# A change to a kernel

A Trainium2 kernel in Tile for eight cores. Each change is traced through the code before it is run; then its result is given, and at the end why.

## The inputs

From the reference program:

~~~python
D_MODEL = 1024
BATCH = 1
SEQ = 256
DEPTH = 2
N_MIXERS = 2
N_A_LAYERS = (DEPTH + 1) // 2
N_B_LAYERS = DEPTH // 2
EPS = 1e-6
D_FF = ((8 * D_MODEL // 3 + 127) // 128) * 128
A_DK = 128
A_DV = 128
A_HEADS = D_MODEL // A_DK
A_CONV = 4
A_CHUNK = 64
B_HD = 64
B_HEADS = D_MODEL // B_HD
B_KV_HEADS = 4
B_WINDOW = 128
B_BLOCK = 128
kernel_name = "hybrid_gdn_swa_sink_macaron"
_drawn_inputs = setup_float32
def setup_float32(seed: int = 0) -> dict:
    key = jax.random.key(0)
    ks = iter(jax.random.split(key, 32))
    f32 = jnp.float32
    nrm = lambda shape, scale: jax.random.normal(next(ks), shape, f32) * scale
    gain = lambda shape: 1.0 + 0.02 * jax.random.normal(next(ks), shape, f32)
    D = D_MODEL
    a_in_cols = 2 * A_HEADS * A_DK + 2 * A_HEADS * A_DV + 2 * A_HEADS
    b_in_cols = (B_HEADS + 2 * B_KV_HEADS) * B_HD
    dt = jnp.exp(jax.random.uniform(next(ks), (N_A_LAYERS, A_HEADS), f32, np.log(1e-3), np.log(1e-1)))
    return {
        "x": jax.random.normal(next(ks), (BATCH, SEQ, D), f32),
        "ffn1_norm": gain((DEPTH, D)),
        "ffn1_w_gu": nrm((DEPTH, D, 2 * D_FF), D ** -0.5),
        "ffn1_w_down": nrm((DEPTH, D_FF, D), D_FF ** -0.5),
        "mix_norm": gain((DEPTH, D)),
        "ffn2_norm": gain((DEPTH, D)),
        "ffn2_w_gu": nrm((DEPTH, D, 2 * D_FF), D ** -0.5),
        "ffn2_w_down": nrm((DEPTH, D_FF, D), D_FF ** -0.5),
        "a_w_in": nrm((N_A_LAYERS, D, a_in_cols), D ** -0.5),
        "a_w_conv": nrm((N_A_LAYERS, A_CONV, 2 * A_HEADS * A_DK + A_HEADS * A_DV), A_CONV ** -0.5),
        "a_A_log": jnp.log(jax.random.uniform(next(ks), (N_A_LAYERS, A_HEADS), f32, 1.0, 16.0)),
        "a_dt_bias": dt + jnp.log(-jnp.expm1(-dt)),
        "a_out_norm": gain((N_A_LAYERS, A_DV)),
        "a_w_out": nrm((N_A_LAYERS, A_HEADS * A_DV, D), (A_HEADS * A_DV) ** -0.5),
        "b_w_in": nrm((N_B_LAYERS, D, b_in_cols), D ** -0.5),
        "b_b_in": nrm((N_B_LAYERS, b_in_cols), 0.02),
        "b_sinks": nrm((N_B_LAYERS, B_HEADS), 1.0),
        "b_w_out": nrm((N_B_LAYERS, B_HEADS * B_HD, D), (B_HEADS * B_HD) ** -0.5),
        "b_b_out": nrm((N_B_LAYERS, D), 0.02),
        "final_norm": gain((D,)),
    }
def setup_float32(seed=0):
    import zlib
    import numpy as np
    out = dict(_drawn_inputs(seed))
    spreads = {}
    factors = {'ffn1_norm': 4.236,
     'mix_norm': 2.841,
     'ffn2_norm': 5.599,
     'a_out_norm': 5.77,
     'b_b_in': 18.434,
     'b_sinks': 28.48,
     'b_b_out': 28.976,
     'final_norm': 8.025}
    for name, (base, spread) in spreads.items():
        noise = np.random.default_rng([zlib.crc32(name.encode()), seed]).standard_normal(out[name].shape)
        drawn = base * np.exp(spread * noise) if base else spread * noise
        out[name] = __import__('jax').numpy.asarray(drawn.astype(out[name].dtype))
    for name, factor in factors.items():
        out[name] = (out[name] * factor).astype(out[name].dtype)
    return out
def setup_inputs():
    return {k: jnp.asarray(v).astype(jnp.bfloat16) for k, v in setup_float32(0).items()}
~~~

## The kernel

This version passes the check below. Parts that the changes do not touch are left out, as marked.

~~~python
import numpy as np
import concourse.bass as bass
import concourse.tile as tile
from concourse import mybir
BF = mybir.dt.bfloat16
F32 = mybir.dt.float32
AF = mybir.ActivationFunctionType
OP = mybir.AluOpType
AX = mybir.AxisListType
G8 = [list(range(8))]
EIGHT = ("core_a", "core_b", "hbm")
NEG = -1.0e30
def input_shard_spec():
    return {
# ... lines 15 to 18 left out
        "a_w_out": (None, EIGHT, None),
        "b_w_out": (None, EIGHT, None),
        "a_A_log": (None, EIGHT),
        "a_dt_bias": (None, EIGHT),
        "b_sinks": (None, EIGHT),
        "b_b_out": (None, EIGHT),
    }
def _consts():
    i = np.arange(128)
    row, col = i[:, None], i[None, :]
    eye = (row == col).astype(np.float32)
# ... lines 30 to 32 left out
    f = [eye, upper, upper]
    f32 = np.concatenate(f, axis=1).astype(np.float32)
    b = [
        eye,
        0.5 * eye,
# ... lines 38 to 50 left out
class Clock:
    def __init__(self):
        self.on = False
        self.slots = {}
        self.reset(0.0, 0.0)
    def reset(self, pe, act):
        self.free = {"T": pe, "V": 0.0, "A": act, "P": 0.0}
        self.w = {}
        self.last = 0.0
        self.used = {}
        self.after = {}
    def slot(self, tag, bufs, name):
        l_ = self.slots.setdefault(tag, [None] * bufs)
        self.after[name] = self.used.get(l_[0], 0.0)
        self.slots[tag] = l_[1:] + [name]
# ... lines 66 to 68 left out
    def span(ap):
        o = ap.offset
        return o, o + sum(abs(s_) * (n_ - 1) for s_, n_ in list(ap.ap)[1:]) + 1
# ... lines 72 to 83 left out
    def op(self, eng, name, args, kw):
        isap = lambda v: hasattr(v, "tensor") and hasattr(v, "offset")
        args = list(args)
        out = kw["out"] if "out" in kw else args.pop(0)
        outs = [out] + [kw[k] for k in ("accum_out",) if kw.get(k) is not None]
        ins = [v for v in args + [v for k, v in kw.items() if k not in ("out", "accum_out")] if isap(v)]
# ... lines 90 to 92 left out
        if eng == "T":
            dur = n * 0.00052 * (4 if any(v.dtype == F32 for v in ins) else 1) + 0.004
        elif eng == "V":
            dur = 0.065 + 0.00095 * n
        elif eng == "A":
            dur = 0.09 + 0.00068 * n + 0.09 * (len(ins) + len(outs) - 2)
        else:
            dur = 0.51 if name == "tensor_tensor" else 0.15 + 0.0012 * n
        st = max([self.free[eng]] + [self.ready(v, eng) for v in ins])
        if eng == "T":
            st = max(st, self.after.get(out.tensor.name, 0.0) + 0.17)
        self.free[eng] = st + dur
        for o in outs + ins:
# ... lines 106 to 109 left out
        self.last = max(self.last, st + dur)
class Timed:
    def __init__(self, clk, eng):
        self.clk, self.eng = clk, eng
    def __getattr__(self, name):
# ... lines 115 to 117 left out
        def call(*args, **kw):
            r = f(*args, **kw)
            if self.clk.on:
                self.clk.op(self.clk.names[id(self.eng)], name, args, kw)
            return r
        return call
def kernel(tc, ins, outs):
# ... lines 125 to 129 left out
    cb_d = nc.inline_tensor(cb_np.astype(ml_dtypes.bfloat16), name="constb")
    clk = Clock()
    V, A, T, P = (Timed(clk, e_) for e_ in (nc.vector, nc.scalar, nc.tensor, nc.gpsimd))
    clk.names = {id(nc.vector): "V", id(nc.scalar): "A", id(nc.tensor): "T", id(nc.gpsimd): "P"}
    S = nc.sync
    with tc.sbuf_pool(name="const", bufs=1) as cp, \
            tc.sbuf_pool(name="work", bufs=2) as wp, \
            tc.psum_pool(name="ps", bufs=2) as pp:
        def ps(tag, shape=(128, 512), dt=F32, bufs=2):
            t_ = pp.tile(list(shape), dt, tag=tag, name=tag, bufs=bufs)
            clk.slot(tag, bufs, t_[:].tensor.name)
            return t_
        cnt = [0]
        def sb(shape, dt, name, bufs=2):
            return wp.tile(shape, dt, tag=name, name=name, bufs=bufs)
        pid = nc.sync.partition_id()
        kvo = (pid // 2) * 64
        xin = cp.tile([128, 2, 1024], BF, name="xin")
        cb = cp.tile([128, cb_np.shape[1]], BF, name="cb")
# ... lines 149 to 154 left out
        wao = cp.tile([128, 1024], BF, name="wao")
        wb = cp.tile([128, 8, 320], BF, name="wb")
        wbo = cp.tile([128, 1024], BF, name="wbo")
# ... lines 158 to 160 left out
        bv = cp.tile([128, 64], BF, name="bv")
        snk = cp.tile([128, 2], BF, name="snk")
        fnw = cp.tile([128, 128], BF, name="fnw")
        bsrc = ins["b_b_in"][0:1, :]
        gate = [None]
        def ld(out_, in_, eng=None):
            i = (eng or S).dma_start(out=out_, in_=in_)
            if gate[0] is not None:
                tc.add_manual_dep(i.ins, gate[0], mybir.DependencyInfo(mybir.DependencyClass.Sync, mybir.DependencyReason.DATA), reason="order loads behind a send")
            return i
        def load_gu_part(l, f, i):
            src = ins[f"ffn{f}_w_gu"][l].rearrange("(c p) (two f) -> p c two f", p=128, two=2)
            two, c = i // 2, 4 * (i % 2)
            ld(wgu[l, f][:, c:c + 4, two, :], src[:, c:c + 4, two, bass.ds(pid * 352, 352)])
        def load_gu(l, f, c0, c1):
            for i in range(4):
                load_gu_part(l, f, i)
        def load_wd(l, f):
            ld(wd[l, f][:, 0:2, :], ins[f"ffn{f}_w_down"][l, 0:256, :].rearrange("(k p) n -> p k n", p=128))
            ld(wd[l, f][:96, 2, :], ins[f"ffn{f}_w_down"][l, 256:352, :])
        asrc = ins["a_w_in"][0].rearrange("(c p) n -> p c n", p=128)
        def load_wa(s):
            ld(wa[:, :, s * 128:s * 128 + 128], asrc[:, :, bass.ds(pid * 128 + s * 1024, 128)])
        def load_ab():
            with nc.allow_non_contiguous_dma(reason="two gate columns"):
                for s in range(2):
                    ld(wa[:, :, 512 + s:513 + s], asrc[:, :, bass.ds(pid + 4096 + 8 * s, 1)])
        bws = ins["b_w_in"][0].rearrange("(c p) n -> p c n", p=128)
        A.dma_start(out=cb[:, 0:128], in_=cb_d[:, 0:128])
        A.dma_start(out=stack[0:8, :], in_=ins["ffn1_norm"][0:1, :].rearrange("l (c f) -> (l c) f", f=128))
        A.dma_start(out=xin[:, 0, :], in_=ins["x"][0, 0:128, :])
        A.dma_start(out=xin[:, 1, :], in_=ins["x"][0, 128:256, :])
        load_gu(0, 1, 0, 8)
        load_wd(0, 1)
        ld(stack[8:10, :], ins["mix_norm"][:, :])
        ld(xown[:], ins["x"][0].rearrange("(h p) f -> p h f", p=128)[:, :, bass.ds(pid * 128, 128)])
        ld(cb[:, 128:256], cb_d[:, 128:256])
        ld(stack[12:24, :], ins["a_w_conv"][0].rearrange("j (s f) -> (j s) f", s=3)[:, bass.ds(pid * 128, 128)])
        ld(stack[10:12, :], ins["ffn2_norm"][:, :])
        load_wa(1)
        ld(alog[:], ins["a_A_log"][0:1, :].to_broadcast([128, 1]))
        ld(adt[:], ins["a_dt_bias"][0:1, :].to_broadcast([128, 1]))
        load_wa(0)
        load_ab()
        ld(cf[:], cf_d[:])
        def small():
            ld(stack[24:25, :], ins["ffn1_norm"][1:2, bass.ds(pid * 128, 128)])
            ld(stack[25:26, :], ins["b_b_out"][0:1, :])
            ld(stack[26:27, :], bsrc[:, bass.ds(pid * 128, 128)])
            ld(stack[27:28, 0:64], bsrc[:, bass.ds(kvo + 1024, 64)])
            ld(stack[27:28, 64:128], bsrc[:, bass.ds(kvo + 1024, 64)])
        def load_plan(n):
# ... lines 213 to 232 stand in the diff
        def cfs(i):
            return cf[:, 128 * i:128 * i + 128]
        eye, eyeh, dU, dL = (cbs(i) for i in range(4))
        offm = [cbs(4 + i) for i in range(3)]
        bm, e16 = cbs(9), cb[:, 1280:1296]
        mprev, mcur = cb[:, 1296:1424], cb[:, 1424:1552]
# ... lines 239 to 263 left out
        with tc.collective(replica_groups=G8, shared_outs=shared, sems=6 * NSUB) as cc:
            sems = list(cc.sems)
            nex = [0]
            def sent():
                gate[0] = cc.last_trigger.ins.name
# ... lines 269 to 271 left out
            class Marks(dict):
                def __init__(self):
                    self.t = {}
                def __setitem__(self, k, v):
                    dict.__setitem__(self, k, v)
                    self.t[k] = clk.last + 0.1
            arr = Marks()
            class Banks:
# ... lines 280 to 287 stand in the diff
                    t = clk.ready(src[:], "D") + dt
                    clk.put(dst[:], t, "D")
                    arr[kind, s, h] = 1
                    arr.t[kind, s, h] = t + 0.1
            def a2a(src, s, h):
                sem = sems.pop(0)
                n = cc.remote_dma_broadcast_einops(a2a_dst[s][h][:], src[:], remote_sem=sem, rearrange="R p S t -> S p R t")
                cc.wait_inc(sem, n, acquire=[a2a_dst[s][h][:]])
                arrive("a2a", s, h, src, a2a_dst[s][h], 1.5)
                sent()
            def ag(src, s, h):
                sem = sems.pop(0)
                n = cc.remote_dma_broadcast_einops(ag_dst[s][h][:], src[:], remote_sem=sem, repeat="R p t -> S p R t")
                cc.wait_inc(sem, n, acquire=[ag_dst[s][h][:]])
                arrive("ag", s, h, src, ag_dst[s][h], 1.5)
                if s == 5:
                    sent()
            def ag_stat(src, s, h):
                sem = sems.pop(0)
# ... lines 307 to 311 left out
            with tc.manual_schedule(engines={E.PE, E.Pool, E.DVE, E.Activation}):
# ... lines 313 to 315 left out
                T.transpose(tp[:, 0:8], stack[0:8, :], eye[0:8, 0:8])
                V.tensor_copy(out=wt[:, 0:8], in_=tp[:, 0:8])
                for h in range(2):
# ... lines 319 to 322 left out
                    for q in range(2):
                        pt = ps("d", (128, 1024), BF)
                        for c in range(4):
                            T.transpose(pt[:, c * 128:(c + 1) * 128], xin[:, h, (4 * q + c) * 128:(4 * q + c + 1) * 128], eye)
                        V.tensor_tensor(out=t[:, 4 * q:4 * q + 4, :], in0=pt[:, 0:512].rearrange("p (c t) -> p c t", c=4),
                                        in1=wt[:, 4 * q:4 * q + 4].unsqueeze(2).to_broadcast([128, 4, 128]), op=OP.mult)
# ... lines 329 to 333 left out
                def late_small(part):
                    n0, n1 = ((8, 10), (10, 24), (24, 28))[part]
                    tp2 = ps("t", (128, 1024), BF)
                    T.transpose(tp2[:, 0:n1], stack[0:n1, :], eye[0:n1, 0:n1])
                    V.tensor_copy(out=wt[:, n0:n1], in_=tp2[:, n0:n1])
                    if part == 0:
                        pt = ps("t", (128, 1024), BF)
                        for h in range(2):
                            T.transpose(pt[:, h * 128:(h + 1) * 128], xown[:, h, :], eye)
                        for h in range(2):
                            V.tensor_copy(out=x32[h][:], in_=pt[:, h * 128:(h + 1) * 128])
                            V.tensor_scalar(out=x32w[h][:], in0=x32[h][:], scalar1=wt[:, 8:9], scalar2=None, op0=OP.mult)
# ... lines 346 to 353 left out
                def rr_row(h):
                    pc = ps("c", bufs=1)
                    T.matmul(pc[:, 0:128], lhsT=rs[h][:].to_broadcast([128, 128]), rhs=eyef, start=True, stop=True)
# ... lines 357 to 378 stand in the diff
                    pf = ps("f", bufs=1)
                    T.matmul(pf[:, 0:n], lhsT=eye, rhs=cb[:, 0:n], start=True, stop=True)
# ... lines 381 to 394 stand in the diff
                    if s > 0:
                        xT[h] = ag_dst[s - 1][h]
                    pg = pg_next.pop() if s == 0 and h == 1 else ps("f", bufs=1) if woven else ps("gu")
                    pa = ps("c", bufs=1) if woven else ps("t" if s == 0 else "gu")
                    parts = ((pa[:, 0:256], 0, 256), (pg[:, 352:448], 256, 352))
                    sg = sb([128, 352], F32, "sg")
                    hh = sb([128, 352], BF, "hh")
# ... lines 402 to 408 left out
                    def mul(i):
                        p_, c0, c1 = parts[i]
                        V.scalar_tensor_tensor(out=hh[:, c0:c1], in0=p_, scalar=rs[h][:], in1=sg[:, c0:c1], op0=OP.mult, op1=OP.mult)
                    if not woven:
# ... lines 413 to 421 stand in the diff
                                g_mm(c)
                        i_ = silu()
                        if h == 1:
                            gate[0] = i_.ins.name
# ... lines 426 to 431 left out
                        else:
                            late_small(0)
                            conv_diag()
                    elif woven:
                        for c in range(0, 8, 2):
                            yield TENSOR
                            g_mm(c)
                            g_mm(c + 1)
                        yield arr, (("st", s - 1, h),)
                        yield from stat_col(s - 1, h)
                        yield
                        silu()
                        for i in range(2):
                            for c in range(0, 8, 4 * i + 4):
                                yield TENSOR
# ... lines 447 to 450 left out
                        fronts.append((s, l, f, h, hh, None))
                        return
                    else:
                        for c in range(8):
                            if c == 4:
                                for _ in stat_col(s - 1, h):
                                    pass
                            g_mm(c)
                        silu()
                    if red is None:
                        red = reduce_other()
                    for i in range(2):
# ... lines 463 to 481 stand in the diff
                    if s == 0 and h == 1:
                        diag_of(2, V)
                        diag_of(1, A)
                    def mm(pd, c0, c1, k):
                        n = 128 if k < 2 else 96
                        if last:
                            T.matmul(pd[:, 0:(c1 - c0) * 128], lhsT=hT[0:n, k, :], rhs=d[0:n, k, c0 * 128:c1 * 128], start=k == 0, stop=k == 2)
                            return
                        for c in range(c0, c1):
# ... lines 491 to 496 stand in the diff
                def gamma(s, h, ident, fine=False):
                    pr = ps("t")
                    for r in range(8):
                        if r == 4:
                            yield
                        T.matmul(pr[:, 0:128], lhsT=ident, rhs=a2a_dst[s][h][:, r, :], start=r == 0, stop=r == 7)
                    wc = wt[:, WCOL[s]:WCOL[s] + 1]
                    xs = sb([128, 128], BF, "xs")
                    if fine:
                        yield
                    V.scalar_tensor_tensor(out=xs[:], in0=pr[:, 0:128], scalar=wc, in1=x32w[h][:], op0=OP.mult, op1=OP.add)
                    ag(xs, s, h)
                    yield
                    V.tensor_tensor(out=x32[h][:], in0=pr[:, 0:128], in1=x32[h][:], op=OP.add)
                    sq = sb([128, 128], BF, "sq")
                    if fine:
                        yield
                    A.activation(out=sq[:], in_=x32[h][:], func=AF.Square)
                    yield
                    T.matmul(pr[:, 128:129], lhsT=sq[:], rhs=onesb[:], start=True, stop=True)
                    st = sb([128, 1], F32, "st")
                    if fine:
                        yield
                    V.tensor_copy(out=st[:], in_=pr[:, 128:129])
                    ag_stat(st, s, h)
                    def prepare():
                        if s == 3:
                            V.tensor_scalar(out=x32[h][:], in0=x32[h][:], scalar1=wt[:, 25:26], scalar2=None, op0=OP.add)
                        if s < 4:
                            V.tensor_scalar(out=x32w[h][:], in0=x32[h][:], scalar1=wt[:, WCOL[s + 1]:WCOL[s + 1] + 1], scalar2=None, op0=OP.mult)
                    pend[h] = prepare
# ... lines 528 to 532 left out
                def diag_of(i, eng):
                    for j in range(4):
                        o_, w_ = diag[:, 4 * i + j, :], wth[:, 3 * j + (0, 2, 1)[i]:3 * j + (0, 2, 1)[i] + 1]
                        if eng is A:
                            A.activation(out=o_, in_=eye, func=AF.Copy, scale=w_)
                        else:
                            V.tensor_scalar(out=o_, in0=eye, scalar1=w_, scalar2=None, op0=OP.mult)
                def conv_diag():
                    late_small(1)
                    V.tensor_scalar(out=wth[:], in0=wt[:, 12:24], scalar1=0.5, scalar2=None, op0=OP.mult)
                    diag_of(0, A)
                def silu_table():
                    preload(AF.Silu)
                    clk.free["A"] += 1.28
                def gdn_setup():
                    run_pend()
# ... lines 549 to 551 left out
                def gdn(h, add):
# ... lines 553 to 582 left out
                    def gates():
# ... lines 584 to 607 left out
                        got["beta"] = 1
                        yield
# ... lines 610 to 615 stand in the diff
                        T.matmul(pG[:, 0:256], lhsT=gl.to_broadcast([128, 128]), rhs=cf[:, 128:384], start=False, stop=True, skip_group_check=True)
                        yield
# ... lines 618 to 621 left out
                        act(out=DD[:, 1, :], in_=pG[:, 128:256], func=AF.Exp, scale=-1.0, bias=Gc)
                        got["DD"] = 1
# ... lines 624 to 629 stand in the diff
                        else:
                            act(out=eG, in_=Gc, func=AF.Exp)
# ... lines 632 to 635 left out
                    def qvs():
                        yield got, ("rr",)
                        V.tensor_tensor(out=cbuf[:, 0:2, k_sl], in0=pq[:, 128:384].rearrange("p (a b) -> p a b", a=2),
# ... lines 639 to 644 stand in the diff
                        qvy = sb([128, 2, 128], F32, "qvy")
                        yield
# ... lines 647 to 652 stand in the diff
                        yield
                        P.tensor_scalar(out=ssq[:, 0:1], in0=ssq[:, 0:1], scalar1=1e-6, scalar2=None, op0=OP.add)
# ... lines 655 to 657 left out
                        if h == 1:
                            yield got, ("eG",)
# ... lines 660 to 665 stand in the diff
                            T.transpose(pt5[:, 128:256], qkn[:, 3, :], eye)
                        yield
# ... lines 668 to 673 stand in the diff
                            P.tensor_scalar(out=kdec[:], in0=qkn[:, 1, :], scalar1=kd, scalar2=None, op0=OP.mult)
# ... lines 675 to 689 stand in the diff
                                yield
                            T.matmul(pz[:, 0:128], lhsT=x_[:, c, :], rhs=wa[:, c, 384:512], start=c == 0, stop=c == 7)
                        yield
                        zg = sb([128, 128], F32, "zg")
                        act(out=zg[:], in_=pz[:, 0:128], func=AF.Tanh, scale=hrs)
# ... lines 695 to 700 stand in the diff
                        got["zgs"] = zgs
                        if h == 1:
                            yield got, ("DD", "v", "eG")
                            mixed["table"] = 1
                    def stats():
                        yield arr, (("st", 0, h),)
                        yield from stat_col(0, h)
                        got["rs"] = 1
                    def states():
# ... lines 710 to 720 stand in the diff
                    yield
                    pab = ps("t")
# ... lines 723 to 730 left out
                    for i in (0, 2):
                        for c in (0, 4):
                            proj(i, pq[:, 128 + 64 * i:256 + 64 * i], c, c + 4)
# ... lines 734 to 749 stand in the diff
                    yield
                    act(out=ky[:], in_=pck[:, 0:128], func=AF.Tanh)
# ... lines 752 to 757 stand in the diff
                    P.tensor_tensor(out=rqk[:, 1:2], in0=ssq[:, 1:2], in1=mhalf[:, 0:1], op=OP.pow)
                    yield
# ... lines 760 to 764 left out
                    T.transpose(pt2[:, 0:128], qkn[:, 1, :], eye)
                    T.transpose(pt2[:, 128:256], qkn[:, 2, :], eye)
# ... lines 767 to 778 left out
                    V.tensor_tensor(out=QQ[:].rearrange("p a b -> p (a b)"), in0=NN[:].rearrange("p a b -> p (a b)"), in1=cb[:, 256:512], op=OP.mult)
                    yield
                    Zc = None
                    for lev in range(4):
# ... lines 783 to 795 left out
                        if lev == 0:
                            V.tensor_tensor(out=Z2[:], in0=e16.unsqueeze(1).to_broadcast([128, 2, 16]), in1=pv_, op=OP.subtract)
# ... lines 798 to 802 left out
                    for i in range(2):
                        V.tensor_tensor(out=ZZ[:, i, :].rearrange("p (b j) -> p b j", b=8), in0=Zc[:, i, :].unsqueeze(1).to_broadcast([128, 8, 16]),
                                        in1=bm.rearrange("p (b j) -> p b j", b=8), op=OP.mult)
                    yield
                    for m in range(3):
# ... lines 808 to 811 left out
                        T.matmul(pn2[:, 0:nz], lhsT=eye, rhs=ZZ[:].rearrange("p a b -> p (a b)")[:, 0:nz], start=True, stop=False, skip_group_check=True)
# ... lines 813 to 852 left out
                    T.transpose(pt3[:, 0:128], og[:], eye)
# ... lines 854 to 857 left out
                    yield from out_proj(wao, ogT, 1, h)
                shared_got = Marks()
                mixed = Marks()
                def out_proj(wo, oT, s, h):
                    def mm(pd, c0, c1, k):
# ... lines 863 to 865 left out
                    yield from down(h, s, mm, 1, False)
                snkf = cp.tile([128, 2], F32, name="snkf")
                kTs, vts = [], []
                def swa_setup():
                    mixed.clear()
                    run_pend()
                    preload(AF.Exp)
                    V.tensor_copy(out=wb[:, :, 192:256], in_=wb[:, :, 128:192])
                    V.tensor_scalar(out=snkf[:], in0=snk[:], scalar1=8.0, scalar2=None, op0=OP.mult)
                def swa(h, add):
                    x_ = xT[h] = ag_dst[3][h]
                    pq = ps("gu")
                    def proj(i):
                        for c in range(8):
                            T.matmul(pq[:, i * 128:(i + 1) * 128], lhsT=wb[:, c, i * 128:(i + 1) * 128], rhs=x_[:, c, :], start=c == 0, stop=c == 7)
# ... lines 881 to 883 left out
                    def stats():
                        yield arr, (("st", 3, h),)
                        yield from stat_col(3, h)
                        got["rs"] = 1
                    def vs():
                        pv = ps("t")
                        for c in range(8):
                            T.matmul(pv[:, 0:64], lhsT=x_[:, c, :], rhs=wb[:, c, 256:320], start=c == 0, stop=c == 7)
                        yield got, ("rs",)
                        V.scalar_tensor_tensor(out=vt[:], in0=pv[:, 0:64], scalar=rs[h][:], in1=bv[:], op0=OP.mult, op1=OP.add)
# ... lines 894 to 905 left out
                    V.tensor_tensor(out=tmp[:], in0=pq[:, 0:256].rearrange("p (a b) -> p a b", a=2),
                                    in1=rr[:].unsqueeze(1).to_broadcast([128, 2, 128]), op=OP.mult)
# ... lines 908 to 915 left out
                    msk = cb[:, 1424:1552] if h == 0 else cb[:, 1296:1552]
                    for hd in range(2):
                        T.matmul(psc[hd][:, 0:nk], lhsT=eye, rhs=msk, start=True, stop=False, skip_group_check=True)
# ... lines 919 to 939 left out
                    if h == 1:
                        mixed["table"] = 1
# ... lines 942 to 950 left out
                    for hd in range(2):
                        pt4 = ps("t", (128, 1024), BF)
                        for bi in range(nb):
                            T.transpose(pt4[:, bi * 128:bi * 128 + 128], pn[:, hd, bi * 128:bi * 128 + 128], eye)
# ... lines 955 to 971 left out
                    yield from out_proj(wbo, oT, 4, h)
                def final(h):
# ... lines 974 to 984 left out
                    sem = sems.pop(0)
                    n = cc.remote_dma_broadcast_einops(sf_dst[h][:], sf[:], remote_sem=sem, repeat="R p t -> S p R t")
                    cc.wait_inc(sem, n, acquire=[sf_dst[h][:]])
                    ag(xs, 5, h)
# ... lines 989 to 1000 left out
                prev = None
# ... lines 1002 to 1015 stand in the diff
                def run_mix(s, fn, setup, l, f):
                    nonlocal prev
# ... lines 1018 to 1020 left out
                    def add(late, g):
                        num[0] += 1
                        chains.append([clk.last, late + bias[0], num[0], g, None])
# ... lines 1024 to 1029 stand in the diff
                    def front():
                        yield mixed, ("table",)
                        yield arr, (("ag", s, 0),)
# ... lines 1033 to 1038 stand in the diff
                            return c_[0]
                        if c_[4] is TENSOR:
                            return max(c_[0], clk.free["T"])
# ... lines 1042 to 1046 left out
                    clk.reset(0.0, 2.1)
                    clk.on = True
                    for key, t_ in ((("ag", s - 1, 0), 0.0), (("st", s - 1, 0), 0.4), (("a2a", s - 1, 1), 2.5)):
                        arr[key] = 1
                        arr.t[key] = t_
                    add(-0.3, reduce(s - 1, 1, prev(True)))
                    add(0.0, half(0))
# ... lines 1054 to 1065 stand in the diff
                        try:
                            ch[4] = next(ch[3])
                        except StopIteration:
                            chains.remove(ch)
# ... lines 1070 to 1075 stand in the diff
                run_ffn(2, 0, 2, woven=True)
                run_ffn(3, 1, 1)
                run_mix(4, swa, swa_setup, 1, 2)
                run_ffn(5, 1, 2, True, woven=True)
                final2(0)
                for _ in prev():
                    pass
                final2(1)
~~~

## The check

Each version is built for the chip and then run in the instruction-level simulator with its race detector on. The run must end, and the outputs must be finite and agree with the reference within bounds. A version can fail by a data race, a semaphore race, a deadlock, NaN or inf, wrong values, a read of memory that it has not written, or a refusal by the build. The simulator fills memory that was never written with NaN and refuses most reads of bytes that still belong to an earlier tile. Tile gives a tile its slot at its first write; tiles of one tag take their slots in the order in which the code first writes them, while other ready work may be reordered; a deadlock over slots is found when the kernel is built. The race detector takes semaphore waits and drains, with what follows from them, as order. Queue order serves between TensorE's matmuls and transposes, except in the row-tile case below; on another engine it does not order a compute instruction's write after an earlier compute instruction's read, whatever the distance. It also counts as data races, when nothing orders them, two engines on one PSUM bank and 32-partition quadrant, reads included; two matmuls from different row tiles of one tiling mode into one bank and quadrant; and two Pool instructions in which different Q7 cores both read or both write the same 16 partitions, the cores being counted from each operand's start partition. A wait on an engine's compute instruction covers its earlier compute instructions. Most reads of SBUF or PSUM bytes last written under another tensor's name are refused, padding included.

## Change 1, to the kernel above

~~~diff
--- before.py
+++ after.py
@@ -213,20 +213,17 @@
             plan = {
                 0: [lambda: ld(cb[:, 256:1296], cb_d[:, 256:1296])],
                 2: [lambda: load_wa(3), lambda: ld(aon[:], ins["a_out_norm"][0:1, :].to_broadcast([128, 128]))],
-                3: [lambda: ld(wao[:], ins["a_w_out"][0]), lambda: load_gu(0, 2, 0, 8), lambda: load_wd(0, 2), small, lambda: load_wd(1, 1)],
-                10: [lambda: ld(wbo[:], ins["b_w_out"][0]), lambda: ld(wb[:, :, 0:128], bws[:, :, bass.ds(pid * 128, 128)])],
-                9: [lambda: ld(wb[:, :, 128:192], bws[:, :, bass.ds(kvo + 1024, 64)]),
-                    lambda: ld(wb[:, :, 256:320], bws[:, :, bass.ds(kvo + 1280, 64)])],
-                11: [lambda: ld(bv[:], bsrc[:, bass.ds(kvo + 1280, 64)].to_broadcast([128, 64])),
-                     lambda: ld(snk[:], ins["b_sinks"][0:1, :].to_broadcast([128, 2])),
-                     lambda: ld(cb[:, 1296:1552], cb_d[:, 1296:1552])],
-                15: [lambda: load_gu_part(1, 2, 3), lambda: load_wd(1, 2),
+                3: [lambda: ld(wao[:], ins["a_w_out"][0]), lambda: load_gu(0, 2, 0, 8), lambda: load_wd(0, 2), small,
+                    lambda: load_gu(1, 1, 0, 8), lambda: load_wd(1, 1)],
+                5: [lambda: ld(wbo[:], ins["b_w_out"][0]), lambda: ld(wb[:, :, 0:128], bws[:, :, bass.ds(pid * 128, 128)]),
+                    lambda: ld(wb[:, :, 128:192], bws[:, :, bass.ds(kvo + 1024, 64)]),
+                    lambda: ld(wb[:, :, 256:320], bws[:, :, bass.ds(kvo + 1280, 64)]),
+                    lambda: ld(bv[:], bsrc[:, bass.ds(kvo + 1280, 64)].to_broadcast([128, 64])),
+                    lambda: ld(snk[:], ins["b_sinks"][0:1, :].to_broadcast([128, 2])),
+                    lambda: ld(cb[:, 1296:1552], cb_d[:, 1296:1552])],
+                15: [lambda: load_gu(1, 2, 0, 8), lambda: load_wd(1, 2),
                      lambda: ld(fnw[:], ins["final_norm"].rearrange("(o n) -> o n", o=1)[:, bass.ds(pid * 128, 128)].to_broadcast([128, 128]))],
             }
-            for i in range(4):
-                plan[5 + i] = [lambda i=i: load_gu_part(1, 1, i)]
-                if i < 3:
-                    plan[12 + i] = [lambda i=i: load_gu_part(1, 2, i)]
             return plan.get(n, [])
         def cbs(i):
             return cb[:, 128 * i:128 * i + 128]
@@ -280,8 +277,13 @@
                 class t:
                     def __class_getitem__(cls, tag):
                         return clk.when(tag)
+                held = {"c": 0, "d": 0}
                 def __contains__(self, tag):
-                    return True
+                    return self.held[tag] < {"c": 1, "d": 2}[tag]
+                def take(self, tag):
+                    self.held[tag] += clk.on
+                def give(self, tag):
+                    self.held[tag] -= clk.on
             banks = Banks()
             def arrive(kind, s, h, src, dst, dt):
                 if clk.on:
@@ -357,22 +359,27 @@
                     rr = sb([128, 128], F32, "rr")
                     A.activation(out=rr[:], in_=pc[:, 0:128], func=AF.Copy)
                     return rr
-                def down(h, s, mm, n_k, ffn):
+                def down(h, s, mm, n_k, ffn, fine=False):
                     src = sb([128, 8, 128], BF, "src")
                     sf = src[:].rearrange("p a b -> p (a b)")
                     pieces = (("d", 0, 4), ("d", 4, 6), ("t", 6, 8)) if ffn else (("d", 0, 2), ("d", 2, 4), ("t", 4, 6), ("gu", 6, 8))
                     for i, (tag, c0, c1) in enumerate(pieces):
+                        if tag == "d" and (fine or not ffn):
+                            yield banks, ("d",)
+                            banks.take("d")
                         pd = ps(tag)
                         w_ = (c1 - c0) * 128
                         for k in range(n_k):
                             mm(pd, c0, c1, k)
-                        if not ffn:
+                        if fine or not ffn:
                             yield
                         if i % 2 == (0 if ffn else 1):
                             A.activation(out=sf[:, c0 * 128:c1 * 128], in_=pd[:, 0:w_], func=AF.Copy)
                         else:
                             V.tensor_copy(out=sf[:, c0 * 128:c1 * 128], in_=pd[:, 0:w_])
-                        if ffn and i == 0:
+                        if tag == "d":
+                            banks.give("d")
+                        if ffn and i == 0 and not fine:
                             yield
                     a2a(src, s, h)
                 def fill(n):
@@ -381,14 +388,14 @@
                 pend = {}
                 def run_pend():
                     for h in list(pend):
-                        if isinstance(h, int):
-                            pend.pop(h)()
+                        pend.pop(h)()
                 pg_next = []
                 def ffn_half(s, l, f, h, last, reduce_other):
                     front = ffn_front(s, l, f, h, reduce_other)
                     for _ in front:
                         pass
-                    ffn_back(*fronts.pop(), last)
+                    for _ in ffn_back(*fronts.pop(), last):
+                        pass
                 fronts = []
                 def ffn_front(s, l, f, h, reduce_other, woven=False):
                     w = wgu[l, f]
@@ -413,9 +420,7 @@
                         run_pend()
                     red = None
                     if s in (2, 5) and h == 1:
-                        for _ in reduce_other():
-                            pass
-                        red = iter(())
+                        red = reduce_other()
                     if s == 0:
                         if h == 0:
                             for c in range(8):
@@ -463,19 +468,26 @@
                         for c in range(8):
                             u_mm(c, i)
                         mul(i)
+                        if s in (2, 5) and h == 1 and i == 0:
+                            next(red, None)
+                            next(red, None)
                     next(red, None)
                     fronts.append((s, l, f, h, hh, red))
-                def ffn_back(s, l, f, h, hh, red, last):
+                def ffn_back(s, l, f, h, hh, red, last, woven=False):
                     d = wd[l, f]
                     ph = ps("t", (128, 1024), BF)
                     hT = sb([128, 3, 128], BF, "hT")
                     for k in range(2):
                         T.transpose(ph[:, k * 128:k * 128 + 128], hh[:, k * 128:k * 128 + 128], eye)
+                    if woven:
+                        yield
                     A.activation(out=hT[:, 0:2, :].rearrange("p a b -> p (a b)"), in_=ph[:, 0:256], func=AF.Copy)
                     if red:
                         next(red, None)
                     ph2 = ps("gu", (128, 1024), BF)
                     T.transpose(ph2[0:96, 0:128], hh[:, 256:352], eye)
+                    if woven:
+                        yield
                     V.tensor_copy(out=hT[0:96, 2, :], in_=ph2[0:96, 0:128])
                     if red:
                         next(red, None)
@@ -491,6 +503,10 @@
                             o_ = (c - c0) * 128
                             T.matmul(pd[:, o_:o_ + 128], lhsT=d[0:n, k, c * 128:(c + 1) * 128], rhs=hT[0:n, k, :],
                                      start=k == 0 and c == c0, stop=k == 2 and c == c1 - 1, skip_group_check=True)
+                    if woven:
+                        yield
+                        yield from down(h, s, mm, 3, True, True)
+                        return
                     for _ in down(h, s, mm, 3, True):
                         for _ in red or ():
                             pass
@@ -610,6 +626,7 @@
                         V.scalar_tensor_tensor(out=gl, in0=e2, scalar=w1, in1=z1, op0=OP.mult, op1=OP.add)
                         yield
                         yield banks, ("d",)
+                        banks.take("d")
                         pG = ps("d")
                         T.matmul(pG[:, 0:256], lhsT=eye, rhs=cb[:, 896:1152], start=True, stop=False, skip_group_check=True)
                         T.matmul(pG[:, 256:257], lhsT=upf, rhs=gl, start=False, stop=True, skip_group_check=True)
@@ -624,6 +641,7 @@
                         yield
                         if h == 0:
                             V.tensor_copy(out=glast, in_=pG[:, 127:128])
+                        banks.give("d")
                         yield
                         if h == 0:
                             act(out=kd, in_=Gc, func=AF.Exp, scale=-1.0, bias=glast)
@@ -639,6 +657,7 @@
                                         in1=got["rr"][:].unsqueeze(1).to_broadcast([128, 2, 128]), op=OP.mult)
                         yield
                         yield banks, ("d",)
+                        banks.take("d")
                         pcqv = ps("d")
                         conv(0, pcqv, 0)
                         conv(1, pcqv, 128)
@@ -647,6 +666,7 @@
                         act(out=qvy[:], in_=pcqv[:, 0:256].rearrange("p (a b) -> p a b", a=2), func=AF.Tanh)
                         yield
                         V.scalar_tensor_tensor(out=qv[:], in0=qvy[:], scalar=1.0, in1=pcqv[:, 0:256].rearrange("p (a b) -> p a b", a=2), op0=OP.add, op1=OP.mult)
+                        banks.give("d")
                         got["v"] = 1
                         yield
                         A.activation(out=jk[:, 0, :], in_=qv[:, 0, :], func=AF.Square, accum_out=ssq[:, 0:1])
@@ -660,6 +680,7 @@
                             P.tensor_scalar(out=qkn[:, 3, :], in0=qv[:, 0, :], scalar1=rqk[:, 0:1], scalar2=eGs, op0=OP.mult, op1=OP.mult)
                         yield
                         yield banks, ("d",)
+                        banks.take("d")
                         pt5 = ps("d", (128, 1024), BF)
                         T.transpose(pt5[:, 0:128], qkn[:, 0, :], eye)
                         if h == 1:
@@ -668,6 +689,7 @@
                         V.tensor_copy(out=qT, in_=pt5[:, 0:128])
                         if h == 1:
                             V.tensor_copy(out=qkT[:, 3, :], in_=pt5[:, 128:256])
+                        banks.give("d")
                         yield got, ("kT", "DD", "eG")
                         if h == 0:
                             kdec = sb([128, 128], BF, "kdec")
@@ -675,15 +697,18 @@
                             got["kdec"] = kdec
                         yield
                         yield banks, ("d",)
+                        banks.take("d")
                         p_ = ps("d")
                         T.matmul(p_[:, 0:128], lhsT=kT, rhs=qT, start=True, stop=True)
                         yield
                         AqT = sb([128, 128], BF, "AqT")
                         V.scalar_tensor_tensor(out=AqT[:], in0=p_[:, 0:128], scalar=128.0 ** -0.5, in1=DD[:, 0, :], op0=OP.mult, op1=OP.mult)
+                        banks.give("d")
                         got["AqT"] = AqT
                     def zs():
                         yield got, ("kT",)
                         yield banks, ("c",)
+                        banks.take("c")
                         pz = ps("c", bufs=1)
                         for c in range(8):
                             if c == 4:
@@ -695,6 +720,7 @@
                         yield
                         zgn = sb([128, 128], F32, "zgn")
                         V.scalar_tensor_tensor(out=zgn[:], in0=zg[:], scalar=1.0, in1=pz[:, 0:128], op0=OP.add, op1=OP.mult)
+                        banks.give("c")
                         yield
                         zgs = sb([128, 128], F32, "zgs")
                         V.scalar_tensor_tensor(out=zgs[:], in0=zgn[:], scalar=hrs, in1=aon[:], op0=OP.mult, op1=OP.mult)
@@ -710,11 +736,13 @@
                         yield got, ("kT", "v", "eG")
                         yield shared_got, ("S",)
                         yield banks, ("d",)
+                        banks.take("d")
                         pks = ps("d")
                         T.matmul(pks[:, 0:128], lhsT=kT, rhs=Sst[:], start=True, stop=True)
                         yield
                         r_ = sb([128, 128], BF, "r_")
                         V.scalar_tensor_tensor(out=r_[:], in0=pks[:, 0:128], scalar=neG, in1=qv[:, 1, :], op0=OP.mult, op1=OP.add)
+                        banks.give("d")
                         got["r"] = r_
                     proj(1, pq[:, 0:128])
                     add(0.0, stats())
@@ -734,16 +762,19 @@
                             yield
                     yield got, ("rs",)
                     yield banks, ("c",)
+                    banks.take("c")
                     pc = ps("c", bufs=1)
                     T.matmul(pc[:, 0:128], lhsT=rs[h][:].to_broadcast([128, 128]), rhs=eyef, start=True, stop=True)
                     yield
                     rr = sb([128, 128], F32, "rr")
                     V.tensor_copy(out=rr[:], in_=pc[:, 0:128])
+                    banks.give("c")
                     yield
                     V.tensor_tensor(out=cbuf[:, 2, k_sl], in0=pq[:, 0:128], in1=rr[:], op=OP.mult)
                     got["rr"] = rr
                     yield
                     yield banks, ("d",)
+                    banks.take("d")
                     pck = ps("d")
                     conv(2, pck, 0)
                     ky = sb([128, 128], F32, "ky")
@@ -752,6 +783,7 @@
                     yield
                     kk = sb([128, 128], BF, "kk")
                     V.scalar_tensor_tensor(out=kk[:], in0=ky[:], scalar=1.0, in1=pck[:, 0:128], op0=OP.add, op1=OP.mult)
+                    banks.give("d")
                     V.scalar_tensor_tensor(out=jk[:, 1, :], in0=kk[:], scalar=1.0, in1=kk[:], op0=OP.mult, op1=OP.mult, accum_out=ssq[:, 1:2])
                     V.tensor_scalar(out=ssq[:, 1:2], in0=ssq[:, 1:2], scalar1=1e-6, scalar2=None, op0=OP.add)
                     yield
@@ -1002,14 +1034,7 @@
                 TENSOR = object()
                 def run_ffn(s, l, f, last=False, woven=False):
                     nonlocal prev
-                    if woven:
-                        if s == 2:
-                            late_small(2)
-                        ffn_back(*fronts.pop(), last)
-                        run_pend()
-                        for _ in prev():
-                            pass
-                    else:
+                    if not woven:
                         ffn_half(s, l, f, 0, last, lambda: prev() if prev else iter(()))
                     ffn_half(s, l, f, 1, last, lambda: final(0) if last else gamma(s, 0, eyeh))
                     prev = (lambda fine=False: final(1)) if last else (lambda fine=False: gamma(s, 1, eyeh, fine))
@@ -1024,6 +1049,8 @@
                     def half(h):
                         yield arr, (("ag", s - 1, h),)
                         yield from fn(h, add)
+                        if h == 1:
+                            mixed["out"] = 1
                     def reduce(s_, h, g):
                         yield arr, (("a2a", s_, h),)
                         yield from g
@@ -1033,6 +1060,18 @@
                         silu_table()
                         weave[0] = True
                         yield from ffn_front(s + 1, l, f, 0, None, True)
+                        weave[0] = False
+                        yield mixed, ("out",)
+                        yield from ffn_back(*fronts.pop(), s == 4, True)
+                    def second():
+                        yield arr, (("a2a", s, 1),)
+                        pend.pop(1)()
+                        if s == 1:
+                            late_small(2)
+                        yield from gamma(s, 1, eye, True)
+                    def last_wait():
+                        yield arr, (("ag", s, 1),)
+                        yield TENSOR
                     weave = [False]
                     def start(c_):
                         if c_[4] is None:
@@ -1054,12 +1093,16 @@
                     add(0.3, half(1))
                     add(-0.3, reduce(s, 0, gamma(s, 0, eye, True)))
                     add(0.15, front())
+                    add(-0.1, second())
+                    add(0.0, last_wait())
                     while chains:
                         can = [(t_ + c_[1], c_[2], t_, c_) for c_ in chains for t_ in (start(c_),) if t_ is not None]
                         _, _, t_, ch = min(can)
                         gap = t_ - clk.free["T"] - 0.25
-                        if gap > 0.07 and not weave[0]:
-                            fill(min(512, int(gap / 0.00052)))
+                        while gap > 0.07 and not weave[0]:
+                            n_ = min(512, int(gap / 0.00052))
+                            fill(n_)
+                            gap -= n_ * 0.00052
                         clk.last = t_
                         bias[0] = ch[1]
                         ch[4] = None
@@ -1070,6 +1113,7 @@
                             continue
                         ch[0] = clk.last + 0.1
                     clk.on = False
+                    print("CLOCK", s, clk.last, clk.free)
                     prev = lambda fine=False: gamma(s, 1, eye, fine)
                 run_ffn(0, 0, 1)
                 run_mix(1, gdn, gdn_setup, 0, 2)
~~~

### Trace

1. The hunks, in order.
- `load_plan`: the split `load_gu_part` entries at 5 to 8 and 12 to 15 become `load_gu(1, 1, 0, 8)` at 3 and `load_gu(1, 2, 0, 8)` at 15; the `wb`, `wbo`, `bv`, `snk`, `cb` loads move to 5.
- `Banks`: `held`, `take`, `give` for PSUM tags "c" (1 slot) and "d" (2 slots).
- `down`: a `fine` flag, plus take and give on "d".
- `run_pend`: the integer filter goes. `ffn_half`: exhausts `ffn_back`, now a generator.
- `ffn_front`: for s 2 and 5, h 1, `red` is advanced in pieces. `ffn_back`: woven yields.
- `gdn`: take and give around "d" and "c" tiles.
- `run_ffn`: the woven preamble goes. `run_mix`: `mixed["out"]`, `ffn_back` inside `front`, chains `second` and `last_wait`, a looped `fill`, a print.

2. Loads. Does each reader still follow its load? `wgu[1, 1]` was loaded at 5 to 8 and now at 3, earlier. `wgu[1, 2]` had parts at 12, 13, 14 and 15; all four are now at 15, where the old plan already had part 3 and `load_wd(1, 2)`. The first reader of the whole tile, the front of stage 5, already needed part 3, so the last write keeps its event. `wb` columns 128:192 move from 9 to 5, ahead of the copy to 192:256 in `swa_setup`; `cb[:, 1296:1552]` moves from 11 to 5, ahead of the mask matmuls. Destinations and shapes are the old ones. Whether the weight tiles share slots is left out; their DMAs are tracked accesses either way.

3. Can the counters leak or stick? `held[tag] += clk.on` adds 1 or 0. Every take in `run_mix` runs while `clk.on` is true, and the loop ends only when `chains` is empty, so each give also counts. First trip: `pck` takes "d", 0 to 1, gives after `kk`. Middle: `pG` may be the second, 2; a third `yield banks, ("d",)` finds 2 < 2 false and stays out. Between take and give there are only plain yields: `pt5` gives before `yield got, ("kT", "DD", "eG")`, and `zs` gives "c" before its wait for `DD`. No holder waits for a mark while holding, so a holder can always go on. The "d" tiles of left-out lines cannot be counted here.

4. Is a tile given back before its last read? For `pG`, the last printed read is `glast` from `pG[:, 127:128]`, then give. For `pcqv`, both Tanh and the multiply precede. For `pck`, `kk` precedes. For `pz`, `zgn` precedes; `zgs` reads only SBUF. For `down`, the evacuating copy precedes. The counter only shapes emission; Tile's own release follows actual accessors.

5. `front` takes `pa = ps("c", bufs=1)` without a take. Could that meet `pz` or `pc`? `front` waits for `mixed["table"]`, which `zs` sets for h 1 after its give, and the `pc` of h 1 was given before `got["rr"]`. No "c" holder among the printed lines remains.

6. `pend`. Before the chains, `gdn_setup` runs `pend[0]` of stage 0. `reduce(0, 1)` then sets `pend[1]`, after `ag_stat`. `second` does `pend.pop(1)()` once `("a2a", 1, 1)` is marked; that comes from `half(1)`, whose `stats` needs `("st", 0, 1)`, marked in the same generator segment that sets `pend[1]`. So the key exists and `x32w[1]` is scaled by `WCOL[1]` before gamma(1, 1) reads it. `front` is woven, so its `if not woven` branch with `run_pend()` is skipped. Later the non-woven h 1 front of stage 2 runs the fresh `pend[0]` and `pend[1]`, after `late_small(2)` has filled `wt` 24 to 27. For stage 4, the popped prepare adds `wt[:, 25:26]` to `x32[1]` before gamma(4, 1) adds its sum. No update is doubled or dropped.

7. Is gamma(s, 1) now run twice? The woven preamble with `prev()` is gone; `prev` from `run_mix` is overwritten by `run_ffn` after its h 1 half, uncalled, since the woven `reduce_other` is gamma(s, 0) or final(0). One `ag` and one `ag_stat` each, so `6 * NSUB` semaphores still serve. The chain clock is computed in Python while the kernel is traced, not on the cores, so the `sems.pop(0)` order agrees on all of them.

8. Tag "t" is not counted. Gamma keeps `pr` from its first matmul to the VectorE copy of the late statistic matmul's result. Could two further "t" tiles be written on PE in between, making the third wait on an instruction behind it? The new "t" tiles beside it are `ph`, the last `down` piece and `tp2`. `ph` is emitted after `mixed["out"]`; `second` waits 1.5 + 0.1 for the a2a arrival. In the order `ph`, (`tp2`), `pr`, `pd`, `ph` is copied out within a step, `tp2` at once, and `pd` takes a slot already read. In the order `pr`, `ph`, `pd` with no statistic matmul between, `pr` holds one slot and `pd` takes that of `ph`, whose copy is emitted before it. After `ph` come the ScalarE copy, `ph2`, a VectorE copy and two "d" pieces of 12 matmuls each (about 0.07 apiece by `dur`, 128 columns), some 2.5 units in all. After `pr`, the remaining chain through the statistic matmul is two VectorE operations, Square and the matmul, under 2 units, with bias -0.1 against 0.15. The printed clock places the matmul first; the exact schedule depends on left-out lines.

9. The red pieces for stage 2, h 1. gamma(2, 0) has four non-fine yield points at most: r 4, after `ag`, after Square. Two `next` at i 0 emit eight matmuls, `xs` and `ag`; the next after the loop emits the addition and Square; `ph` is the second "t" tile; the `next` after it emits the statistic matmul and `ag_stat`. Only then does `down` write its "t" piece as a third tile, so the slot can free. The extra `next(red, None)` calls meet a default. For stage 5 the body of `final` is left out.

10. Operands: `ffn_back` woven keeps the same matmuls, with `yield from down(h, s, mm, 3, True, True)`; three pieces, (0, 4), (4, 6), (6, 8), cover columns 0 to 1024, the widest 512 fp32, one 2 KiB bank, the limit the Trainium skill's PSUM page gives. `fronts.pop()` in `front` takes the tuple it pushed, `red` None. `fill` in the loop keeps n at most 512 and at least 134; the "f" tile `pg` is fully emitted before `weave[0] = False`.

11. Weighing. No step reached a failure. The riskiest new access is the `down` "t" piece of the woven `ffn_back` beside gamma's `pr`; it is closed by the copy of `ph`, emitted before that piece, with a small remaining chance of a slot cycle. The forecast is that the version passes.

Verdict before the run: it passes the check (chance of passing: 73 in 100).

### Result

The version passed the check.

## Why change 1 passed

A near version deadlocked:

~~~text
concourse.bass_interp.DeadlockException: Deadlock detected!
Tile c_730 (needed by I-731, InstMatmult from kernel.py::119) is waiting for a slot of tag 'c' (without tag= or offset=, a tile's tag is its name) of pool 'ps' (bufs=1); all of that tag's slots are held by c_713.
If the tiles on a line above must be live at the same time, raise bufs= for their tag or give some of them another tag.
Core 0, ins I-732, InstMatmult from kernel.py::119 deadlocked waiting for instruction I-731, InstMatmult from kernel.py::119 to start in instruction I-732
[cut]
~~~

From that version to this one (the hunks that bear on the fault; 13 others are left out):

~~~diff
--- before.py
+++ after.py
@@ -278,6 +278,11 @@
                     def __class_getitem__(cls, tag):
                         return clk.when(tag)
+                held = {"c": 0, "d": 0}
                 def __contains__(self, tag):
-                    return True
+                    return self.held[tag] < {"c": 1, "d": 2}[tag]
+                def take(self, tag):
+                    self.held[tag] += clk.on
+                def give(self, tag):
+                    self.held[tag] -= clk.on
             banks = Banks()
             def arrive(kind, s, h, src, dst, dt):
@@ -687,8 +704,10 @@
                         AqT = sb([128, 128], BF, "AqT")
                         V.scalar_tensor_tensor(out=AqT[:], in0=p_[:, 0:128], scalar=128.0 ** -0.5, in1=DD[:, 0, :], op0=OP.mult, op1=OP.mult)
+                        banks.give("d")
                         got["AqT"] = AqT
                     def zs():
                         yield got, ("kT",)
                         yield banks, ("c",)
+                        banks.take("c")
                         pz = ps("c", bufs=1)
                         for c in range(8):
@@ -702,4 +721,5 @@
                         zgn = sb([128, 128], F32, "zgn")
                         V.scalar_tensor_tensor(out=zgn[:], in0=zg[:], scalar=1.0, in1=pz[:, 0:128], op0=OP.add, op1=OP.mult)
+                        banks.give("c")
                         yield
                         zgs = sb([128, 128], F32, "zgs")
@@ -741,4 +763,5 @@
                     yield got, ("rs",)
                     yield banks, ("c",)
+                    banks.take("c")
                     pc = ps("c", bufs=1)
                     T.matmul(pc[:, 0:128], lhsT=rs[h][:].to_broadcast([128, 128]), rhs=eyef, start=True, stop=True)
@@ -746,4 +769,5 @@
                     rr = sb([128, 128], F32, "rr")
                     V.tensor_copy(out=rr[:], in_=pc[:, 0:128])
+                    banks.give("c")
                     yield
                     V.tensor_tensor(out=cbuf[:, 2, k_sl], in0=pq[:, 0:128], in1=rr[:], op=OP.mult)
~~~

The easiest place to break is tag "c", which has one PSUM slot: `pz = ps("c", bufs=1)` in `zs` and `pc = ps("c", bufs=1)` in `gdn` come from separate chains. `zs` yields in the middle of its eight matmuls (`if c == 4:`), and both chains yield between the matmul and its reader.

In the near version `__contains__` returns True, so `yield banks, ("c",)` delays only by the estimate `clk.when(tag)`. Another chain can then emit its first "c" matmul before the holder's remaining instructions. The message shows this: c_730, needed by I-731, waits for the only slot, held by c_713, and I-732 waits behind I-731. A likely pair is half-emitted `pz` as holder and `pc` as waiter; the message does not name them.

The rule is that a tile takes its slot at its first write, as stated with the check, and holds it until its last access, together with `tc.manual_schedule(engines={E.PE, E.Pool, E.DVE, E.Activation})`, which makes each listed engine issue its instructions in the order in which the code wrote them. In this version `return self.held[tag] < {"c": 1, "d": 2}[tag]`, with `banks.take("c")` and `banks.give("c")` after the last reader is emitted, keeps the second chain out. The kernel before the change also returned True; no counter protected it, only its waits on marks and the order its simulated clock chose, without the chains `second` and `last_wait`.

On a chip. No chip run of this version is shown, and a pass in the simulator leaves that open.

The trace in hindsight. The forecast was right. Steps 3 and 4 carry the real reason, that a holder emits its last read before `give`, but the trace never tried "c" without the counter, and step 11 names tag "t" as the riskiest place instead.

Step 8 is false: "two "d" pieces of 12 matmuls each". Pieces (0, 4) and (4, 6) make 12 and 6, or three wider ones each where `last` is set, about 1.27 units of matmul or slightly less; with both copies about 1.7, not "some 2.5". Step 9 is loose rather than false: it says "four non-fine yield points at most" and lists three, which are all that is printed; the end of `gamma` may lie in left-out lines.

Step 5 argues only for h 1; h 0 rests on `("ag", s, 0)` and left-out lines. Steps 3, 4 and 8 also rested on left-out lines. The pass settles the "t" order and the unseen "d" tiles for this emitted schedule only.

To carry over. When chains are added to an emission scheduler whose generators share a one-slot PSUM tag, check that each generator is kept out until the holder's last matmul and last reader have been emitted, rather than delayed by a time estimate.
